# A change to a kernel

A Trainium2 kernel in Tile. Each change is traced through the code before it is run; then its result is given, and at the end why.

## The inputs

From the reference program:

~~~python
D_MODEL = 2048
BATCH = 1
SEQ = 256
DEPTH = 2
N_MEM = 256
NUM_MIXERS = 2
N_A = (DEPTH + 1) // 2
N_B = DEPTH // 2
MIX_WIDTH = (3 * D_MODEL) // 4
XA_HEADS = 4
XA_WIDTH = D_MODEL - MIX_WIDTH
XA_DIM = XA_WIDTH // XA_HEADS
HGRN_HEAD_DIM = 128
HGRN_HEADS = MIX_WIDTH // HGRN_HEAD_DIM
GLA_HEADS = 4
GLA_KEY_WIDTH = MIX_WIDTH // 2
GLA_DK = GLA_KEY_WIDTH // GLA_HEADS
GLA_DV = MIX_WIDTH // GLA_HEADS
GLA_GATE_RANK = 16
GLA_GATE_NORMALIZER = 16.0
CHUNK = 64
D_FF = ((8 * D_MODEL // 3 + 255) // 256) * 256
EPS = 1e-6
HGRN_IN = 4 * MIX_WIDTH + XA_WIDTH
GLA_IN = 2 * GLA_KEY_WIDTH + 2 * MIX_WIDTH + GLA_GATE_RANK + XA_WIDTH
kernel_name = "hgrn2_gla_interleaved_memxattn_trunk"
_drawn_inputs = setup_inputs
def setup_inputs(seed: int = 0) -> dict:
    key = jax.random.key(seed)
    ks = jax.random.split(key, 20)
    f32 = jnp.float32
    def nrm(k, shape, scale):
        return jax.random.normal(k, shape, f32) * scale
    def gain(k, shape):
        return 1.0 + 0.02 * jax.random.normal(k, shape, f32)
    return {
        "x": jax.random.normal(ks[0], (BATCH, SEQ, D_MODEL), f32),
        "mem": jax.random.normal(ks[1], (BATCH, N_MEM, D_MODEL), f32),
        "norm_mix": gain(ks[2], (DEPTH, D_MODEL)),
        "norm_ffn": gain(ks[3], (DEPTH, D_MODEL)),
        "norm_mem": gain(ks[4], (D_MODEL,)),
        "norm_final": gain(ks[5], (D_MODEL,)),
        "hgrn_w_in": nrm(ks[6], (N_A, D_MODEL, HGRN_IN), D_MODEL ** -0.5),
        "hgrn_lb_logits": nrm(ks[7], (N_A, MIX_WIDTH), 0.5),
        "hgrn_onorm": gain(ks[8], (N_A, HGRN_HEAD_DIM)),
        "gla_w_in": nrm(ks[9], (N_B, D_MODEL, GLA_IN), D_MODEL ** -0.5),
        "gla_w_gk": nrm(ks[10], (N_B, GLA_GATE_RANK, GLA_KEY_WIDTH), GLA_GATE_RANK ** -0.5),
        "gla_b_gk": nrm(ks[11], (N_B, GLA_KEY_WIDTH), 0.01),
        "gla_onorm": gain(ks[12], (N_B, GLA_DV)),
        "w_mem_kv": nrm(ks[13], (DEPTH, D_MODEL, 2 * XA_WIDTH), D_MODEL ** -0.5),
        "w_out": nrm(ks[14], (DEPTH, D_MODEL, D_MODEL), D_MODEL ** -0.5),
        "w_gate_up": nrm(ks[15], (DEPTH, D_MODEL, 2 * D_FF), D_MODEL ** -0.5),
        "w_down": nrm(ks[16], (DEPTH, D_FF, D_MODEL), D_FF ** -0.5),
    }
def setup_inputs(seed=0):
    import zlib
    import numpy as np
    out = dict(_drawn_inputs(seed))
    spreads = {}
    factors = {'norm_ffn': 2.727,
     'norm_mem': 8.0,
     'norm_final': 7.528,
     'hgrn_onorm': 4.132,
     'gla_b_gk': 25.355,
     'gla_onorm': 40.937}
    for name, (base, spread) in spreads.items():
        noise = np.random.default_rng([zlib.crc32(name.encode()), seed]).standard_normal(out[name].shape)
        drawn = base * np.exp(spread * noise) if base else spread * noise
        out[name] = __import__('jax').numpy.asarray(drawn.astype(out[name].dtype))
    for name, factor in factors.items():
        out[name] = (out[name] * factor).astype(out[name].dtype)
    return out
~~~

## The kernel

This version passes the check below. Parts that the changes do not touch are left out, as marked.

~~~python
from contextlib import ExitStack
import numpy as np
import concourse.bass as bass
import concourse.tile as tile
from concourse import mybir
from concourse._compat import with_exitstack
F32 = mybir.dt.float32
F32R = mybir.dt.float32r
BF16 = mybir.dt.bfloat16
U8 = mybir.dt.uint8
AF = mybir.ActivationFunctionType
ALU = mybir.AluOpType
AX = mybir.AxisListType
P = 128
T = 256
NT = T // P
D = 2048
KT = D // P
NQ = KT // 4
MIX = 1536
XA = 512
XH = 4
DFF = 5632
GR = 16
DK = 192
DV = 384
EPS = 1e-6
LEVELS = (1, 2, 4, 8, 16, 32, 64)
@with_exitstack
def trunk_kernel(ctx: ExitStack, tc: tile.TileContext, x, mem, norm_mix, norm_ffn, norm_mem,
# ... lines 31 to 33 left out
    const = ctx.enter_context(tc.tile_pool(name="const", bufs=1))
    wts = ctx.enter_context(tc.tile_pool(name="wts", bufs=1))
    away = ctx.enter_context(tc.tile_pool(name="away", bufs=1, space=bass.MemoryType.DRAM))
    opp = ctx.enter_context(tc.tile_pool(name="opp", bufs=8))
    work = ctx.enter_context(tc.tile_pool(name="work", bufs=1))
    small = ctx.enter_context(tc.tile_pool(name="small", bufs=4))
    psum = ctx.enter_context(tc.tile_pool(name="psum", bufs=8, space=bass.MemoryType.PSUM))
    def bank(name):
        return psum.tile([P, 512], F32, tag="bank", name=name)
    mm_ps = aux_ps = bank
    ident = const.tile([P, P], F32, name="ident")
# ... lines 45 to 47 left out
    for q, tg in enumerate(("F", "K", "Q", "sc")):
        mtok.append(work.tile([P, NT, 512], F32, tag=tg, name=f"mtok{q}"))
    def load_mem(q):
        nc.sync.dma_start(out=mtok[q], in_=mem_v[:, :, q * 512:(q + 1) * 512])
    load_mem(0)
    mrow = work.tile([P, P], F32, tag="T", name="mrow")
    nc.gpsimd.memset(mrow, 0.0)
    nc.sync.dma_start(out=mrow[0:KT, :], in_=norm_mem.rearrange("(k p) -> k p", p=P))
    prow = work.tile([P, P], F32, tag="scx", name="prow")
    nc.gpsimd.memset(prow, 0.0)
    h = const.tile([P, NT, D], F32, name="h")
    mask = const.tile([P, len(LEVELS) + 1, 64], U8, name="mask")
    mhalf = const.tile([P, 32], F32, name="mhalf")
    nc.vector.memset(mhalf, -0.5)
    gm = const.tile([P, KT], F32, name="gm")
# ... lines 63 to 65 left out
    pv = const.tile([P, P], F32, name="pv")
# ... lines 67 to 72 left out
    lbt = const.tile([P, 4, 12], F32, name="lbt")
    lb = lbt[:, 2, :]
    oml = lbt[:, 3, :]
    def load_x(i):
        x_v = x[0].rearrange("(t p) d -> p t d", p=P)
        nc.sync.dma_start(out=h[:, :, i * 512:(i + 1) * 512], in_=x_v[:, :, i * 512:(i + 1) * 512])
    def load_params():
# ... lines 80 to 91 left out
        maskf = work.tile([P, len(LEVELS) + 1, 64], F32, tag="Q", name="maskf")
# ... lines 93 to 104 left out
    class Engine:
        kept = False
        def __init__(self, engine):
            self.engine = engine
            self.last = self.hold = None
        def __getattr__(self, name):
            func = getattr(self.engine, name)
            def issue(*args, **kwargs):
                ins = func(*args, **kwargs)
                if Engine.kept:
                    tc.keep_in_program_order(ins)
                elif self.hold:
                    tc.add_manual_dep(ins.ins, self.hold, mybir.DependencyInfo(
                        mybir.DependencyClass.NoSync, mybir.DependencyReason.DATA), reason="held")
                self.hold, self.last = None, ins.ins.name
                return ins
            return issue
    pe, ve, ac = Engine(nc.tensor), Engine(nc.vector), Engine(nc.scalar)
    def here():
        return [(e, e.last) for e in (ve, ac)]
    def held(behind, func, *args):
        for e, last in behind:
            e.hold = last
        return func(*args)
    waiting = []
    def due(key, work):
        waiting.append((key, len(waiting), work))
        waiting.sort(key=lambda w: w[0])
    def mark(key):
        while waiting and waiting[0][0] <= key:
            waiting.pop(0)[2]()
    def rstd(ss, n, dim, name):
        v = small.tile([P, 8], F32, tag="rv", name=f"{name}_v")
        r = small.tile([P, 8], F32, tag="rr", name=f"{name}_r")
        ve.tensor_scalar(out=v[:, 0:n], in0=ss, scalar1=1.0 / dim, scalar2=EPS, op0=ALU.mult, op1=ALU.add)
        nc.gpsimd.tensor_tensor(out=r[:, 0:n], in0=v[:, 0:n], in1=mhalf[:, 0:n], op=ALU.pow)
        return r
    def square_sum(src, acc, name):
        junk = work.tile([P, 512], BF16, tag="junk", name=f"junk_{name}")
        ac.activation(out=junk[:, 0:src.shape[1]], in_=src, func=AF.Square, accum_out=acc)
    class Quad:
        def __init__(self, tag, name):
            self.h = opp.tile([P, 4, T], F32R, tag=tag, name=f"{name}h")
            self.l = opp.tile([P, 4, T], F32R, tag=tag, name=f"{name}l")
        def x(self, k, t):
            return self.h[:, k, t * P:(t + 1) * P], self.l[:, k, t * P:(t + 1) * P]
        def put(self, k, n, ps, gain=None):
            ho = self.h[:, k:k + n, :].rearrange("p k t -> p (k t)")
            lo = self.l[:, k:k + n, :].rearrange("p k t -> p (k t)")
            if gain is None:
                ac.activation(out=ho, in_=ps, func=AF.Copy)
                ve.tensor_tensor(out=lo, in0=ps, in1=ho.bitcast(F32), op=ALU.subtract)
            else:
                ac.activation(out=ho, in_=ps, func=AF.Copy, scale=gain)
                ve.scalar_tensor_tensor(out=lo, in0=ps, scalar=gain, in1=ho.bitcast(F32),
                                               op0=ALU.mult, op1=ALU.subtract)
    def transposes(srcs, name):
        ps = aux_ps(name)
        turns(ps, [src(t) for src in srcs for t in range(NT)])
        return ps
    def turns(ps, srcs):
        for i, src in enumerate(srcs):
            pe.matmul(ps[:, i * P:(i + 1) * P], src, ident, start=i == 0, stop=i == len(srcs) - 1,
                             is_transpose=True, skip_group_check=True)
    def make_quad(quad, src, gains, same=False):
        for j in range(2):
            ps = transposes([lambda t, k=2 * j + i: src(k, t) for i in range(2)], f"tp_{quad.h.name}{j}")
            if gains is None or same:
                quad.put(2 * j, 2, ps, gains(0) if gains else None)
            else:
                for i in range(2):
                    quad.put(2 * j + i, 1, ps[:, i * T:(i + 1) * T], gains(2 * j + i))
        return quad
    pending = []
    def later(*pieces):
        pending.extend(pieces)
    def step():
        if pending:
            piece = pending.pop(0)
            if piece:
                piece()
    def flush():
        while pending:
            step()
    n_w = [0]
    def side(shape, name):
        return wts.tile(shape, F32, tag="parts", name=name, bufs=6)
    def new_raw():
        i = n_w[0]
        n_w[0] += 1
        return i, wts.tile([P, 4, 512], F32, tag="raw", name=f"raw{i}", bufs=3)
    def split(src, name, by=2):
        n, m = src.shape[1:]
        if n == 1:
            both = wts.tile([P, 2, 1, 512], F32R, tag="part", name=f"parts{name}", bufs=2)
        else:
            both = wts.tile([P, 2, 2, 512], F32R, tag="parts", name=f"parts{name}", bufs=6)
        for k in range(0, n, by):
            j = min(k + by, n)
            ac.copy(out=both[:, 0, k:j, 0:m], in_=src[:, k:j, :])
            ve.tensor_tensor(out=both[:, 1, k:j, 0:m], in0=src[:, k:j, :],
                                    in1=both[:, 0, k:j, 0:m].bitcast(F32), op=ALU.subtract)
        return [(both[:, 0, k, 0:m], both[:, 1, k, 0:m]) for k in range(n)]
    def weights(w, k0, nk, c0, n):
        i, raw = new_raw()
        m = 1 if i == 0 else nk
        for j in range(0, nk, m):
            nc.sync.dma_start(out=raw[:, j:j + m, 0:n],
                              in_=w[(k0 + j) * P:(k0 + j + m) * P, c0:c0 + n].rearrange("(k p) c -> p k c", p=P))
        return [p for k in range(0, nk, 2) for p in split(raw[:, k:k + 2, 0:n], f"{i}_{k}", 1 if i == 0 else 2)]
# ... lines 215 to 250 left out
    PAIRS = "SSOSSOSB"
    HOMES = (("hq", "hq"),) * 4 + (("F", "K"), ("T", "sc"), ("Q", None), ("v", "gate"))
    FACTORS = {"S": ("x10", "x00", "x01", "x11", "s", "d0", "u", "z"), "O": ("x10", "x00", "x01", "x11", "d0", "d1"),
               "B": ("x10", "x00", "x01", "x11", "s", "d0", "u", "z", "d1")}
    class Forms:
        def __init__(self, p, name):
# ... lines 257 to 260 left out
            if tl is None:
                both = work.tile([P, 2, n, P], F32R, tag=th, name=f"{name}hl")
                self.h, self.l = both[:, 0], both[:, 1]
            else:
                pool = opp if th == "hq" else work
                self.h = pool.tile([P, n, P], F32R, tag=th, name=f"{name}h")
                self.l = pool.tile([P, n, P], F32R, tag=tl, name=f"{name}l")
            self.name = name
        def get(self, name):
            i = self.names.index(name)
            return self.h[:, i, :], self.l[:, i, :]
        def put(self, ps, gains):
            g = work.tile([P, 8, P], F32, tag="stg", name=f"{self.name}g", bufs=2)
# ... lines 274 to 277 left out
            def parts(i, j, n):
                ac.copy(out=self.h[:, i:i + n, :], in_=g[:, j:j + n, :])
                tt(out=self.l[:, i:i + n, :], in0=g[:, j:j + n, :], in1=self.h[:, i:i + n, :].bitcast(F32), op=ALU.subtract)
# ... lines 281 to 293 left out
    TIMES = {"S": (1,) * 7, "O": (0, 2, 2, 2, 2, 0, 0), "H": (0, 2, 2, 2, 1, 0, 1)}
    def load_pair(raw, w, p, c0, c1, n):
        if n_w[0] == 1:
            for k, j, c in ((0, 0, c0), (0, 1, c1), (1, 3, c0), (1, 2, c1)):
                nc.sync.dma_start(out=raw[:, j, 0:n], in_=w[(2 * p + k) * P:(2 * p + k + 1) * P, c:c + n])
            return
        for j, c in ((slice(0, 4, 3), c0), (slice(1, 3), c1)):
            nc.sync.dma_start(out=raw[:, j, 0:n],
                              in_=w[2 * p * P:(2 * p + 2) * P, c:c + n].rearrange("(k p) c -> p k c", p=P))
    def seven(i, raw, between=None):
# ... lines 304 to 307 left out
        if between:
            between()
        tt(out=raw[:, 0:2, :], in0=raw[:, 0:4:2, :], in1=raw[:, 1:2, :].broadcast_to([P, 2, n]), op=ALU.subtract)
        tt(out=raw[:, 2, :], in0=raw[:, 2, :], in1=raw[:, 0, :], op=ALU.add)
        tt(out=raw[:, 3, :], in0=raw[:, 3, :], in1=raw[:, 2, :], op=ALU.subtract)
        t5, t7 = split(raw[:, 0:2, :], f"{i}c")
        t6, t4 = split(raw[:, 2:4, :], f"{i}d")
        return {1: ("x00", b00), 2: ("x01", b10), 3: ("z", b11), 4: ("x11", t4), 5: ("s", t5), 6: ("u", t6), 7: ("d0", t7)}
    def further(g):
        tt = ve.tensor_tensor
        ve.scalar_tensor_tensor(out=g[:, 4, :], in0=g[:, 1, :], scalar=-1.0, in1=g[:, 3, :], op0=ALU.mult, op1=ALU.subtract)
        tt(out=g[:, 5, :], in0=g[:, 0, :], in1=g[:, 1, :], op=ALU.subtract)
        tt(out=g[:, 6, :], in0=g[:, 3, :], in1=g[:, 5, :], op=ALU.subtract)
        tt(out=g[:, 7, :], in0=g[:, 2, :], in1=g[:, 6, :], op=ALU.subtract)
    class Pair:
        MORE = ("s", "d0", "u", "z")
        def __init__(self, name, more):
            self.main = opp.tile([P, 2, 4, P], F32R, tag="hq", name=f"{name}x")
            self.more = opp.tile([P, 2, 4, P], F32R, tag="tq", name=f"{name}m") if more else None
            self.name = name
        def x(self, k, t):
            return self.main[:, 0, 2 * k + t, :], self.main[:, 1, 2 * k + t, :]
        def get(self, name):
            if name in self.MORE:
                i = self.MORE.index(name)
                return self.more[:, 0, i, :], self.more[:, 1, i, :]
            return self.x(int(name[2]), int(name[1]))
        def put(self, ps, gains):
            v = ps.rearrange("p (a t) -> p a t", t=P)
            if self.more is None:
                for k in range(2):
                    a = slice(2 * k, 2 * k + 2)
                    ac.activation(out=self.main[:, 0, a, :], in_=v[:, a, :], func=AF.Copy, scale=gains[k])
                    ve.scalar_tensor_tensor(out=self.main[:, 1, a, :], in0=v[:, a, :], scalar=gains[k],
                                                   in1=self.main[:, 0, a, :].bitcast(F32), op0=ALU.mult, op1=ALU.subtract)
                return
            g = work.tile([P, 8, P], F32, tag="stg", name=f"{self.name}g", bufs=2)
            for k in range(2):
                a = slice(2 * k, 2 * k + 2)
                ac.activation(out=g[:, a, :], in_=v[:, a, :], func=AF.Copy, scale=gains[k])
            further(g)
            for part, j in ((self.main, 0), (self.more, 4)):
                ac.copy(out=part[:, 0], in_=g[:, j:j + 4, :])
                ve.tensor_tensor(out=part[:, 1], in0=g[:, j:j + 4, :], in1=part[:, 0].bitcast(F32), op=ALU.subtract)
    class Pairs:
        def __init__(self, a, b):
            self.pairs = a, b
        def x(self, k, t):
            return self.pairs[k // 2].x(k % 2, t)
    class More:
        def __init__(self, quad, j, tag, name):
            self.x = lambda k, t: quad.x(2 * j + k, t)
            a = slice(2 * j, 2 * j + 2)
            g = work.tile([P, 8, P], F32, tag="stg", name=f"{name}g", bufs=2)
            ve.tensor_tensor(out=g[:, 0:4, :], in0=quad.h[:, a, :].bitcast(F32).rearrange("p k (t c) -> p (k t) c", c=P),
                             in1=quad.l[:, a, :].bitcast(F32).rearrange("p k (t c) -> p (k t) c", c=P), op=ALU.add)
            further(g)
            self.more = (opp if tag == "hq" else work).tile([P, 2, 4, P], F32R, tag=tag, name=f"{name}m")
            ac.copy(out=self.more[:, 0], in_=g[:, 4:8, :])
            ve.tensor_tensor(out=self.more[:, 1], in0=g[:, 4:8, :], in1=self.more[:, 0].bitcast(F32), op=ALU.subtract)
        def get(self, name):
            if name in Pair.MORE:
                i = Pair.MORE.index(name)
                return self.more[:, 0, i, :], self.more[:, 1, i, :]
            return self.x(int(name[2]), int(name[1]))
    class Half:
        def __init__(self, quads, p):
            self.x = lambda k, t: quads[p // 2].x(p % 2 * 2 + k, t)
    def project_two(pairs, plan, w, c0, c1, n, name, give, view=lambda ps: ps, onto=None, prep=None, behind=None):
        ps, out = {}, []
        if any(c.isdigit() for c in plan):
            order, plan = [int(c) for c in plan[::2]], plan[1::2]
        else:
            sevens, plains = iter(range(len(PAIRS))), iter(range(plan.count("S"), len(PAIRS)))
            order = [next(sevens if c == "S" else plains) for c in plan]
        left = {b: plan.count("S") * (b < 8) + 2 * plan.count("-") * (b in (2, 3, 4, 8)) for b in range(1, 9)}
        def product(b, left_factor, right):
            first = b not in ps
            if first:
                ps[b] = bank(f"{name}p{b}")
            left[b] -= 1
            (xh, xl), (hi, lo) = left_factor, right
            acc = ps[b][:, 0:n]
            pe.matmul(acc, xh, hi, start=first, stop=False)
            pe.matmul(acc, xh, lo, start=False, stop=False)
            pe.matmul(acc, xl, hi, start=False, stop=left[b] == 0)
        def add(to, b, other):
            ve.tensor_tensor(out=to, in0=view(ps[b][:, 0:n]), in1=other, op=ALU.add)
        def early():
            l, r = give()
            out.extend((l(0), l(1), r(0), r(1)))
            s0, s1, e1, e0 = out
            ac.copy(out=s0, in_=view(ps[1][:, 0:n]))
            add(e1, 6, s0)
            add(s1, 7, e1)
            add(e0, 5, s1)
            add(e1, 5, e1)
            if onto:
                for to, part in zip(onto, out):
                    ve.tensor_tensor(out=to, in0=to, in1=part, op=ALU.add)
                out[:] = onto
        for at, (p, kind) in enumerate(zip(order, plan)):
            if prep:
                prep(at)
            i, raw = new_raw()
            if kind == "S":
                load_pair(raw, w, p, c0, c1, n)
                todo = held(behind, seven, i, raw[:, :, 0:n]) if behind else seven(i, raw[:, :, 0:n])
                last = at == plan.rindex("S")
                for b in (1, 6, 7, 5, 2, 4, 3) if last else (3, 2, 1, 5, 7, 6, 4):
                    product(b, pairs[p].get(todo[b][0]), todo[b][1])
                if last and at == len(plan) - 1:
                    early()
                elif len(pending) > MANY:
                    step()
                continue
            load_pair(raw, w, p, c0, c1, n)
            b00, b01 = split(raw[:, 0:2, 0:n], f"{i}a", 2 if i else 1)
            b11, b10 = split(raw[:, 2:4, 0:n], f"{i}b")
            if at > 0 and at == plan.rindex("S") + 1:
                early()
            for k, (lf, rt) in enumerate(((b00, b01), (b10, b11))):
                step()
                for b, t, right_factor in ((2, 0, lf), (4, 1, lf), (8, 1, rt), (3, 0, rt)):
                    if b == 8 and len(pending) > MANY:
                        step()
                    product(b, pairs[p].x(k, t), right_factor)
        for to, b in zip(out, (2, 4, 3, 8)):
            add(to, b, to)
    def project_halves(forms, kinds, w, c0, c1, name, key, keep):
        left = {b: sum(TIMES[kind][b - 1] for kind in kinds) for b in range(1, 8)}
        ps = {}
        def product(b, left_factor, right):
            first = b not in ps
            if first:
                ps[b] = bank(f"{name}p{b}")
            left[b] -= 1
            (xh, xl), (hi, lo) = left_factor, right
            pe.matmul(ps[b], xh, hi, start=first, stop=False)
            pe.matmul(ps[b], xh, lo, start=False, stop=False)
            pe.matmul(ps[b], xl, hi, start=False, stop=left[b] == 0)
        for p, kind in enumerate(kinds):
            Engine.kept = keep <= p
            i, raw = new_raw()
            load_pair(raw, w, p, c0, c1, 512)
            x = forms[p].get
            last = p == len(PAIRS) - 1
            if kind == "S":
                todo = seven(i, raw, lambda: mark(key + p))
                for b in (1, 2, 6, 7, 5, 4, 3) if last else (1, 3, 2, 5, 7, 6, 4):
                    product(b, x(todo[b][0]), todo[b][1])
            else:
                b00, b01 = split(raw[:, 0:2, :], f"{i}a")
                mark(key + p)
                b11, b10 = split(raw[:, 2:4, :], f"{i}b")
                todo = [[(2, "x00", b00), (5, "x10", b01), (4, "x10", b00), (3, "d0", b01)]]
                if kind == "O":
                    todo.append([(2, "x01", b10), (5, "x11", b11), (4, "x11", b10), (3, "d1", b11)])
                else:
                    ve.tensor_tensor(out=raw[:, 3, :], in0=raw[:, 3, :], in1=raw[:, 2, :], op=ALU.subtract)
                    e1, = split(raw[:, 3:4, :], f"{i}c")
                    todo.append([(2, "x01", b10), (3, "x01", b11), (7, "x11", b11), (4, "x11", e1)])
                todo = [m for ms in zip(*todo) for m in ms] if last else todo[0] + todo[1]
                for b, f, right in todo:
                    product(b, x(f), right)
            step()
        return ps
    SEVEN = 3
    MANY = 12
    def h_quad(hq, q, gain, ss, name, queue=later, sevens=SEVEN):
        for t in range(NT):
            square_sum(h[:, t, q * 512:(q + 1) * 512], ss[:, t, q:q + 1], f"{name}{q}{t}")
        def turn():
            both = []
            for p in (2 * q, 2 * q + 1):
                both.append(Pair(f"{name}{p}", p < sevens))
                ps = transposes([lambda t, c=(2 * p + k) * P: h[:, t, c:c + P] for k in range(2)], f"tp_{name}{p}")
                both[-1].put(ps, [gain[:, 2 * p + k:2 * p + k + 1] for k in range(2)])
            hq[q] = Pairs(*both)
            hq.setdefault("pairs", {}).update({2 * q: both[0], 2 * q + 1: both[1]})
        queue(turn)
    def h_forms(forms, n, gain, ss, name):
        for t in range(NT):
            square_sum(h[:, t, n * 512:(n + 1) * 512], ss[:, t, n:n + 1], f"{name}{n}{t}")
        def turn(p):
            forms[p] = Forms(p, f"{name}{p}")
            ps = aux_ps(f"tp_{name}{p}")
            turns(ps, [h[:, t, (2 * p + k) * P:(2 * p + k + 1) * P] for t, k in ((1, 0), (0, 0), (0, 1), (1, 1))])
            forms[p].put(ps, [gain[:, 2 * p + k:2 * p + k + 1] for k in range(2)])
        later(lambda: turn(2 * n), lambda: turn(2 * n + 1))
    def h_scale(ss, name):
        red = small.tile([P, NT], F32, tag="hred", name=f"{name}_red")
        ve.reduce_sum(out=red, in_=ss, axis=AX.X)
        return rstd(red, NT, D, name)
    def new_ss(name):
        return small.tile([P, NT, NQ], F32, tag="hss", name=name)
    def add_h(ps, c0, n):
        for t in range(NT):
            hs = h[:, t, c0:c0 + n]
            ve.tensor_tensor(out=hs, in0=ps[t][:, 0:n], in1=hs, op=ALU.add)
    MEM = ("0-1-2-4-3S5S6-7-", "0-1-2-4-3S5S6-7-")
    def more_of(quads, p, tag, name, behind=None):
        pairs = quads["pairs"]
        pairs[p] = held(behind, More, quads[p // 2], p % 2, tag, name) if behind else More(quads[p // 2], p % 2, tag, name)
    def quad_pairs(quads):
        quads["pairs"] = {p: Half(quads, p) for p in range(len(PAIRS))}
    memq = {}
    quad_pairs(memq)
    def prep_mem(at):
        seen = [int(c) // 2 for c in MEM[0][:2 * at:2]]
        p = int(MEM[0][2 * at])
        q = p // 2
        if q not in seen:
            if q > 0:
                load_mem(q)
            memq[q] = make_quad(Quad("tq", f"mem{q}"), lambda k, t: mtok[q][:, t, k * P:(k + 1) * P],
                                lambda k: g_mem[:, 4 * q + k:4 * q + k + 1])
            for p in (2 * q, 2 * q + 1):
                if f"{p}S" in MEM[0]:
                    later(None, lambda p=p: more_of(memq, p, "hq", f"mem{p}"))
        if at >= 4:
            load_x(at - 4)
    def mem_scale():
        mss = small.tile([P, NT, 4], F32, tag="mss", name="mss", bufs=1)
        for q in range(NQ):
            for t in range(NT):
                square_sum(mtok[q][:, t, :], mss[:, t, q:q + 1], f"m{q}{t}")
        mred = small.tile([P, NT], F32, tag="mred", name="mred", bufs=1)
        ve.reduce_sum(out=mred, in_=mss, axis=AX.X)
        return rstd(mred, NT, D, "rm")
    kT, vm = [], []
    for l in range(2):
        kv = side([P, 2, XH * T], f"kv{l}")
        kT.append(kv[:, 0, :].rearrange("p (h t) -> p h t", t=T))
        vm.append(kv[:, 1, :].rearrange("p (m c) -> p m c", c=XA))
        ks = work.tile([P, NT, XA], F32, tag="stg", name=f"ks{l}", bufs=2)
        project_two(memq["pairs"], MEM[l], w_mem_kv[l], 0, XA, XA, f"m{l}",
                    lambda: [lambda t: ks[:, t, :], lambda t: vm[l][:, t, :]], prep=prep_mem if l == 0 else None)
        if l == 0:
            rm = mem_scale()
            load_params()
            hq, ss, first_turns = {}, new_ss("ss_x"), []
            for q in range(NQ):
                h_quad(hq, q, g_mix[0], ss, "hx", later if q > 1 else first_turns.append)
        for d in (ks, vm[l]):
            for t in range(NT):
                ac.activation(out=d[:, t, :], in_=d[:, t, :], func=AF.Copy, scale=rm[:, t:t + 1])
        def turn_keys(l=l, ks=ks):
            for j in range(2):
                tp = transposes([lambda t, c=2 * j + i: ks[:, t, c * P:(c + 1) * P] for i in range(2)], f"tk{l}{j}")
                ve.tensor_copy(kT[l][:, 2 * j:2 * j + 2, :].rearrange("p h t -> p (h t)"), tp)
        later(turn_keys)
    kv_out = away.tile([P, 2, XH * T], F32, name="kv_out")
    later(lambda: nc.scalar.dma_start(out=kv_out, in_=kv))
    def attention(l, ps, r, yq):
        xs = work.tile([P, NT, XA], F32, tag="stg", name=f"xs{l}", bufs=2)
        for t in range(NT):
            for c0, src in ps[t]:
                ac.activation(out=xs[:, t, c0:c0 + src.shape[1]], in_=src, func=AF.Copy, scale=r[:, t:t + 1])
        scale = float(P) ** -0.5
        st = {}
        def turn_queries():
            st["xT"] = xT = work.tile([P, XH, T], F32, tag="Q", name=f"xT{l}")
            for j in range(2):
                tp = transposes([lambda t, c=2 * j + i: xs[:, t, c * P:(c + 1) * P] for i in range(2)], f"tx{l}{j}")
                ve.tensor_copy(xT[:, 2 * j:2 * j + 2, :].rearrange("p h t -> p (h t)"), tp)
        def softmax(t):
            xT = st["xT"]
            prob = st["prob", t] = work.tile([P, XH, T], F32, tag="FK"[t], name=f"prob{l}{t}")
            mx, nb, sm, rs = [small.tile([P, XH], F32, tag=tg, name=f"{tg}{l}{t}") for tg in ("mx", "nb", "sm", "rs")]
            for j in range(2):
                sp = aux_ps(f"as{l}{t}{j}")
                for i in range(2):
                    pe.matmul(sp[:, i * T:(i + 1) * T], xT[:, 2 * j + i, t * P:(t + 1) * P],
                                     kT[l][:, 2 * j + i, :], start=True, stop=True)
                ve.tensor_reduce(out=mx[:, 2 * j:2 * j + 2], in_=sp.rearrange("p (h m) -> p h m", h=2),
                                        axis=AX.X, op=ALU.max)
                ve.tensor_scalar(out=nb[:, 2 * j:2 * j + 2], in0=mx[:, 2 * j:2 * j + 2],
                                        scalar1=-scale, scalar2=None, op0=ALU.mult)
                for i in range(2):
                    c = 2 * j + i
                    ac.activation(out=prob[:, c, :], in_=sp[:, i * T:(i + 1) * T], func=AF.Exp,
                                         scale=scale, bias=nb[:, c:c + 1], accum_out=sm[:, c:c + 1])
            ve.reciprocal(out=rs, in_=sm)
            for c in range(XH):
                ve.tensor_scalar(out=prob[:, c, :], in0=prob[:, c, :],
                                        scalar1=rs[:, c:c + 1], scalar2=None, op0=ALU.mult)
        def turn_probs(m):
            pT = st["pT", m] = work.tile([P, XH, T], F32, tag=("T", "sc")[m], name=f"pT{l}{m}")
            for j in range(2):
                tp = transposes([lambda t, c=2 * j + i: st["prob", t][:, c, m * P:(m + 1) * P] for i in range(2)],
                                f"ap{l}{m}{j}")
                ve.tensor_copy(pT[:, 2 * j:2 * j + 2, :].rearrange("p h t -> p (h t)"), tp)
        def mix():
            quad = yq[3] = Quad("tq", f"y{l}_3")
            for j in range(2):
                op = aux_ps(f"ao{l}{j}")
                for i in range(2):
                    c = 2 * j + i
                    for m in range(2):
                        pe.matmul(op[:, i * T:(i + 1) * T], vm[l][:, m, c * P:(c + 1) * P],
                                         st["pT", m][:, c, :], start=m == 0, stop=m == 1)
                quad.put(2 * j, 2, op)
        later(turn_queries, None, lambda: softmax(0), lambda: softmax(1), None,
              lambda: turn_probs(0), lambda: turn_probs(1), mix)
    def decays(st, F, name):
        n = F.shape[1]
        tots = work.tile([P, n * T], F32, tag="T", name=f"T{name}")
        st["T"] = {1: F.rearrange("p n t -> p (n t)")}
        at = 0
        for m in LEVELS[:-1]:
            tv = st["T"][m].rearrange("p (b o) -> p b o", o=2)
            nb = n * T // (2 * m)
            st["T"][2 * m] = tots[:, at:at + nb]
            ve.tensor_tensor(out=st["T"][2 * m], in0=tv[:, :, 0], in1=tv[:, :, 1], op=ALU.mult)
            at += nb
    def put_queries(st, Q, n0, n, ps, scale):
        v = ps.rearrange("p (n c o) -> p n c o", n=n, o=2)
        qv = Q[:, 0, n0:n0 + n, :].rearrange("p n (c o) -> p n c o", o=2)
        t2 = st["T"][2].rearrange("p (n c) -> p n c", c=T // 2)[:, n0:n0 + n, :]
        ac.activation(out=qv[:, :, :, 0], in_=v[:, :, :, 0], func=AF.Copy, scale=scale)
        for i in range(n):
            ac.activation(out=Q[:, 1, n0 + i, :].rearrange("p (b o m) -> p b o m", o=2, m=2)[:, :, 1, :],
                                 in_=v[:, i, :, 1].rearrange("p (b m) -> p b m", m=2), func=AF.Copy, scale=scale)
        ve.scalar_tensor_tensor(out=qv[:, :, :, 1], in0=v[:, :, :, 1], scalar=scale, in1=t2,
                                       op0=ALU.mult, op1=ALU.mult)
    def gated_scores(st, heads, name):
        nh = len(heads)
        ng = NT * nh
        def place(at, cols, i, ps, m):
            rows, n = ps.shape[0], at.shape[1]
            nb = 64 // m
            ve.copy_predicated(
                out=at[0:rows].rearrange("p g (b o m) -> p g b o m", o=2, m=m)[:, :, :, cols, :],
                mask=mask[0:rows, i, :].rearrange("p (b m) -> p b m", m=m).unsqueeze(1).broadcast_to([rows, n, nb, m]),
                data=ps.rearrange("p g (b m) -> p g b m", m=m))
        def grow(m):
            Q, K = st["Q"], st["K"]
            nb = K.shape[1] * T // (2 * m)
            tv = st["T"][m].rearrange("p (b o) -> p b o", o=2)
            qv = Q[:, 0, :, :].rearrange("p n (b o m) -> p (n b) o m", o=2, m=m)[:, :, 1 if m > 1 else 0, :]
            kv = K.rearrange("p n (b o m) -> p (n b) o m", o=2, m=m)[:, :, 0, :]
            ve.tensor_tensor(out=qv, in0=qv, in1=tv[:, :, 0].unsqueeze(2).broadcast_to([P, nb, m]), op=ALU.mult)
            ve.tensor_tensor(out=kv, in0=kv, in1=tv[:, :, 1].unsqueeze(2).broadcast_to([P, nb, m]), op=ALU.mult)
        def score(ps, f, t, q, i, parts, n=P):
            pe.matmul(ps[0:n], st["K"][:, f, t * P:t * P + n], q, start=i == 0, stop=i == len(parts) - 1)
        def even_diagonal():
            sc = st["sc"] = work.tile([P, ng, P], F32, tag="sc", name=f"sc{name}")
            nc.gpsimd.memset(sc, 0.0)
            ps = aux_ps(f"sd{name}").rearrange("p (g c) -> p g c", c=64)
            for t in range(NT):
                for a, parts in enumerate(heads):
                    for i, f in enumerate(parts):
                        q = st["Q"][:, 0, f, t * P:(t + 1) * P].rearrange("p (c o) -> p c o", o=2)[:, :, 0]
                        score(ps[:, t * nh + a, :], f, t, q, i, parts)
            place(sc, 0, 0, ps[:, 0:ng, :], 1)
            grow(1)
        def pairs():
            sc = st["sc"]
            for t in range(NT):
                ps = aux_ps(f"sp{name}{t}").rearrange("p (g x c) -> p g x c", x=2, c=64)
                for a, parts in enumerate(heads):
                    for i, f in enumerate(parts):
                        q = st["Q"][:, :, f, t * P:(t + 1) * P].rearrange("p x (b o m) -> p x b o m", o=2, m=2)[:, :, :, 1, :]
                        score(ps[:, a, :, :].rearrange("p x (b m) -> p x b m", m=2), f, t, q, i, parts)
                place(sc[:, t * nh:(t + 1) * nh, :], 1, 1, ps[:, 0:nh, 1, :], 1)
                place(sc[:, t * nh:(t + 1) * nh, :], 1, 2, ps[:, 0:nh, 0, :], 2)
            grow(2)
        def level(li):
            m = LEVELS[li]
            keys = max(P - m, 96)
            ps = aux_ps(f"sl{name}{m}").rearrange("p (g c) -> p g c", c=64)
            for t in range(NT):
                for a, parts in enumerate(heads):
                    for i, f in enumerate(parts):
                        q = st["Q"][:, 0, f, t * P:(t + 1) * P].rearrange("p (b o m) -> p b o m", o=2, m=m)[:, :, 1, :]
                        score(ps[:, t * nh + a, :].rearrange("p (b m) -> p b m", m=m), f, t, q, i, parts, keys)
            place(st["sc"], 1, 1 + li, ps[0:keys, 0:ng, :], m)
            grow(m)
        def across():
            scx = st["scx"] = work.tile([P, nh, P], F32, tag="scx", name=f"scx{name}")
            px = aux_ps(f"px{name}")
            for a, parts in enumerate(heads):
                for i, f in enumerate(parts):
                    score(px[:, a * P:(a + 1) * P], f, 0, st["Q"][:, 0, f, P:T], i, parts)
            ac.copy(out=scx.rearrange("p a t -> p (a t)"), in_=px[:, 0:nh * P])
        return [even_diagonal, None, pairs, None, lambda: level(2), lambda: level(3), None, lambda: level(4),
                lambda: level(5), None, lambda: level(6), across]
    def readout(st, a, nh, t, v, ops):
        sc, scx = st["sc"], st["scx"]
        if t == 0:
            pe.matmul(ops, sc[:, a, :], v(0), start=True, stop=True)
        else:
            pe.matmul(ops, scx[:, a, :], v(0), start=True, stop=False)
            pe.matmul(ops, sc[:, nh + a, :], v(1), start=False, stop=True)
    def hgrn_group(w, g, hq, r, yq):
        st = {}
        def stages(plan, *what):
            dst = []
            def give():
                for c0, name, func in what:
                    tag, bufs = ("stg", 2) if name in "fq" else (name, 1)
                    dst.append(work.tile([P, NT, 512], F32, tag=tag, name=f"{name}s{g}", bufs=bufs))
                return [lambda t, d=d: d[:, t, :] for d in dst]
# ... lines 712 to 717 left out
        def turn_f():
            F = work.tile([P, 4, T], F32, tag="F", name=f"F{g}")
            K = st["K"] = work.tile([P, 4, T], F32, tag="K", name=f"K{g}")
            for j in range(2):
                tp = transposes([lambda t, c=2 * j + i: fs[:, t, c * P:(c + 1) * P] for i in range(2)], f"tf{g}{j}")
                for i in range(2):
                    c = 2 * j + i
                    ve.tensor_scalar(out=F[:, c, :], in0=tp[:, i * T:(i + 1) * T],
                                            scalar1=oml[:, 4 * g + c:4 * g + c + 1],
                                            scalar2=lb[:, 4 * g + c:4 * g + c + 1], op0=ALU.mult, op1=ALU.add)
            ve.tensor_scalar(out=K, in0=F, scalar1=-1.0, scalar2=1.0, op0=ALU.mult, op1=ALU.add)
            decays(st, F, f"h{g}")
        def turn_q():
            Q = st["Q"] = work.tile([P, 2, 4, T], F32, tag="Q", name=f"Q{g}")
            for j in range(2):
                tp = transposes([lambda t, c=2 * j + i: qs[:, t, c * P:(c + 1) * P] for i in range(2)], f"tq{g}{j}")
                put_queries(st, Q, 2 * j, 2, tp, 1.0)
        def read():
            for t in range(NT):
# ... lines 737 to 739 left out
                ss = small.tile([P, 4], F32, tag="oss", name=f"oss{g}{t}")
# ... lines 741 to 747 left out
        def turn_y():
            yq[g] = make_quad(Quad("tq", f"y0_{g}"), lambda k, t: gate[:, t, k * P:(k + 1) * P], lambda k: g_ho, same=True)
# ... lines 750 to 753 left out
    def hgrn(hq, r, yq):
        w = hgrn_w_in[0]
        later(*first_turns)
        ps = project(hq, (2, 3, 0, 1), w, 4 * MIX, XA, "hx")
        attention(0, [[(0, ps[t])] for t in range(NT)], r, yq)
        for g in range(3):
            hgrn_group(w, g, hq, r, yq)
    def gla_pair(w, pr, dec, decay, hq, r, yq):
        kw = MIX // 2
        st = {}
        def turn_k():
            decays(st, dec[pr], f"g{pr}")
            K = st["K"] = work.tile([P, 4, T], F32, tag="K", name=f"GK{pr}")
            for j in range(2):
                tp = transposes([lambda t, i=i: ks[:, t, j, i * P:(i + 1) * P] for i in range(2)], f"tgk{pr}{j}")
                ac.copy(out=K[:, 2 * j:2 * j + 2, :].rearrange("p h t -> p (h t)"), in_=tp)
        def turn_q():
            Q = st["Q"] = work.tile([P, 2, 4, T], F32, tag="Q", name=f"GQ{pr}")
            for j in range(2):
                tp = transposes([lambda t, i=i: qs[:, t, j, i * P:(i + 1) * P] for i in range(2)], f"tgq{pr}{j}")
                put_queries(st, Q, 2 * j, 2, tp, float(DK) ** -0.5)
        def read(a):
            hd = 2 * pr + a
            for t in range(NT):
                po = aux_ps(f"gpo{hd}{t}")
                readout(st, a, 2, t, lambda s: v[a][:, s, :], po[:, 0:DV])
                ss = small.tile([P, 4], F32, tag="oss", name=f"goss{hd}{t}")
                square_sum(po[:, 0:DV], ss[:, 0:1], f"go{hd}{t}")
                ro = rstd(ss[:, 0:1], 1, DV, f"gro{hd}{t}")
                ve.scalar_tensor_tensor(out=gate[a][:, t, :], in0=po[:, 0:DV], scalar=ro[:, 0:1],
                                               in1=gate[a][:, t, :], op0=ALU.mult, op1=ALU.mult)
        def turn_y(a):
            hd = 2 * pr + a
            for i in range(3):
                f = 3 * hd + i
                q, k = divmod(f, 4)
                if k == 0:
                    yq[q] = Quad("tq", f"y1_{q}")
                tp = transposes([lambda t: gate[a][:, t, i * P:(i + 1) * P]], f"ty1_{f}")
                yq[q].put(k, 1, tp[:, 0:T], g_go[:, i:i + 1])
        dst = []
        def give():
            for name in "kq":
                dst.append(work.tile([P, NT, 2, T], F32, tag="stg", name=f"gs{name}{pr}", bufs=2))
                nc.gpsimd.memset(dst[-1][:, :, :, DK:T], 0.0)
            return [lambda t, d=d: d[:, t, :, 0:DK] for d in dst]
# ... lines 800 to 810 left out
        for a in range(2):
            def give():
                for dst, tag in ((gate, "gate"), (v, "v")):
                    dst.append(work.tile([P, NT, DV], F32, tag=tag, name=f"g{tag}{pr}{a}"))
                return [lambda t, d=d[a]: d[:, t, :] for d in (gate, v)]
# ... lines 816 to 821 left out
    def gla(hq, r, yq):
# ... lines 823 to 839 left out
        def turn_low():
            tp = transposes([lambda t: low[:, t, :]], "tlow")
            ve.tensor_copy(lowT, tp[:, 0:T])
        def decay(pr):
            F = dec[pr] = work.tile([P, 4, T], F32, tag="F", name=f"GF{pr}")
            ab = work.tile([P, 4, T], F32, tag="stg", name=f"ab{pr}", bufs=2)
# ... lines 846 to 867 left out
    PARTS = ((0,), (1, 2), (3, 4), (5, 6), (7, 8), (9, 10))
    KINDS = ("SHOSHOSO", "HHOSSOSO", "SHOSSOSO", "SSOSSOHS", "SSOSSOSS")
    WHEN = (dict(sums=101, gate=101, turn=((102, 103), (104, 105)), back=(13, 101)),
# ... lines 871 to 873 left out
    def ffn(l, forms, r, after, tail=None):
        sq = {}
        def up_block(b):
# ... lines 877 to 880 left out
            def sums():
                got["e"] = e = work.tile([P, NT, 512], F32, tag="stg", name=f"e{l}_{b}", bufs=2)
                got["s"] = s = work.tile([P, NT, 512], F32, tag="stg", name=f"s{l}_{b}", bufs=2)
                e0, e1, s0, s1 = e[:, 0, :], e[:, 1, :], s[:, 0, :], s[:, 1, :]
                ac.copy(out=e0, in_=ps[1])
                for out, p, q in ((s0, 2, e0), (e1, 6, e0), (s1, 7, e1), (e1, 5, e1), (e0, 5, s1),
                                  (s1, 4, s1), (e1, 3, e1)):
                    ve.tensor_tensor(out=out, in0=ps[p], in1=q, op=ALU.add)
            def gate():
                e, s = got["e"], got["s"]
                for t in range(NT):
                    ac.activation(out=s[:, t, :], in_=s[:, t, :], func=AF.Silu, scale=r[:, t:t + 1])
                for t in range(NT):
                    ve.scalar_tensor_tensor(out=s[:, t, :], in0=e[:, 1 - t, :], scalar=r[:, t:t + 1], in1=s[:, t, :],
                                            op0=ALU.mult, op1=ALU.mult)
            def turn(j):
                if j == 0:
                    sq[b] = Quad("tq", f"s{l}_{b}")
                got[j] = transposes([lambda t, c=(2 * j + i) * P: got["s"][:, t, c:c + P] for i in range(2)],
                                    f"tp_{sq[b].h.name}{j}")
# ... lines 901 to 917 left out
            def give_back():
                for t in range(NT):
                    ac.copy(out=hs[:, t, :], in_=ps[t])
# ... lines 921 to 932 left out
    OUT = "4-5-2-0S6S7-3S1-"
    flush()
    r = h_scale(ss, "rx")
    for l in range(2):
# ... lines 937 to 943 left out
        def y_done():
            flush()
            turned[:] = [here()]
        def one(n, order):
            ps = project(yq, order, w_out[l], 512 * n, 512, f"wo{l}_{n}", prep=lambda q: n == 0 and q == 2 and y_done())
            add_h(ps, 512 * n, 512)
# ... lines 950 to 953 left out
        def give():
            parts.extend(work.tile([P, NT, 512], F32, tag="stg", name=f"wo{l}_{n}s", bufs=2) for n in range(2))
            return [lambda t, d=d: d[:, t, :] for d in parts]
# ... lines 957 to 968 left out
        else:
            gf = []
            def close(n, t):
                hs = h[:, t, n * 512:(n + 1) * 512]
                square_sum(hs, ss[:, t, n:n + 1], f"fin{n}{t}")
                if n < NQ - 1:
                    ve.tensor_tensor(out=hs, in0=hs, in1=gf[-1][:, n % 2 * 512:(n % 2 + 1) * 512], op=ALU.mult)
            def last(n):
                if n % 2 == 0:
                    gf.append(work.tile([P, 1024], F32, tag="stg", name=f"gf{n}", bufs=2))
                    nc.scalar.dma_start(out=gf[-1], in_=norm_final[n * 512:n * 512 + 1024].partition_broadcast(P))
                for t in range(NT):
                    close(n, t)
            out_v = out[0].rearrange("(t p) d -> p t d", p=P)
            def tail(t, ps):
# ... lines 984 to 986 left out
                red = small.tile([P, NT], F32, tag="hred", name=f"fin_red{t}")
# ... lines 988 to 1000 left out
_INS = ['x', 'mem', 'norm_mix', 'norm_ffn', 'norm_mem', 'norm_final', 'hgrn_w_in', 'hgrn_lb_logits',
        'hgrn_onorm', 'gla_w_in', 'gla_w_gk', 'gla_b_gk', 'gla_onorm', 'w_mem_kv', 'w_out',
        'w_gate_up', 'w_down']
_OUTS = [((1, T, D), 'float32')]
def _constants():
    ident = np.eye(P, dtype=np.float32)
    mask = np.zeros((P, len(LEVELS) + 1, 64), np.float32)
    for c in range(64):
        mask[2 * c, 0, c] = 1
        mask[2 * c:2 * c + 2, 1, c] = 1
        for i, m in enumerate(LEVELS[1:]):
            b = c // m
            mask[2 * b * m:(2 * b + 1) * m, 2 + i, c] = 1
    return {'ident': ident, 'mask': mask}
def kernel(**inputs):
# ... lines 1016 to 1020 left out
    for name, a in {**given, **_constants()}.items():
        arrays[f"in_{name}_dram"] = a
        args.append(nc.dram_tensor(f"in_{name}_dram", a.shape, mybir.dt.from_np(a.dtype), kind="ExternalInput").ap())
    for i, (shape, dtype) in enumerate(_OUTS):
        dt = mybir.dt.from_np(np.dtype(dtype))
        args.append(nc.dram_tensor(f"out_{i}_dram", shape, dt, kind="ExternalOutput").ap())
# ... lines 1027 to 1031 left out
~~~

## The check

Each version is built for the chip and then run in the instruction-level simulator with its race detector on. The run must end, and the outputs must be finite and agree with the reference within bounds. A version can fail by a data race, a semaphore race, a deadlock, NaN or inf, wrong values, a read of memory that it has not written, or a refusal by the build. The simulator fills memory that was never written with NaN and refuses most reads of bytes that still belong to an earlier tile. Tile gives a tile its slot at its first write; tiles of one tag take their slots in the order in which the code first writes them, while other ready work may be reordered; a deadlock over slots is found when the kernel is built.

## Change 1, to the kernel above

~~~diff
--- before.py
+++ after.py
@@ -505,7 +505,7 @@
         for t in range(NT):
             hs = h[:, t, c0:c0 + n]
             ve.tensor_tensor(out=hs, in0=ps[t][:, 0:n], in1=hs, op=ALU.add)
-    MEM = ("0-1-2-4-3S5S6-7-", "0-1-2-4-3S5S6-7-")
+    MEM = ("0-1-2-4-6-5S3S7-", "0-1-2-4-6-5S3S7-")
     def more_of(quads, p, tag, name, behind=None):
         pairs = quads["pairs"]
         pairs[p] = held(behind, More, quads[p // 2], p % 2, tag, name) if behind else More(quads[p // 2], p % 2, tag, name)
~~~

### Trace

1. The single hunk changes both `MEM` strings from order 0,1,2,4,3,5,6,7 with kinds `----SS--` to order 0,1,2,4,6,5,3,7 with kinds `-----SS-`. It touches the order in `project_two`, the timing of `prep_mem`, the `later` queue, tags "tq", "hq", "stg", "raw", "parts" and "bank".

2. Counts. `plan.count("S")` stays 2 and `plan.count("-")` stays 6, and each pair 0 to 7 appears once. `left` is unchanged: 2 for b in 1,5,6,7; 14 for 2,3,4; 12 for 8. `start=first` and `stop=left[b] == 0` follow from `ps` and `left`, not from position, and eight products still take eight banks. `plan.rindex("S")` is 6, so `early()` fires at at=7 by `at == plan.rindex("S") + 1`, after both S trips have completed banks 1,5,6,7. The closing `add(to, b, to)` finds `out` filled.

3. `prep_mem`, layer 0. `seen` holds the quads of earlier positions. at=0 builds q0, at=1 nothing, at=2 builds q1 and queues `None, more_of(3)`. at=3 (p=4) builds q2 and queues `None, more_of(5)`. at=4 (p=6) builds q3, with no S pair. Positions 5,6,7 need q2, q1, q3, all built. `Half.x` looks up `quads[p // 2]` at call time, so each quad exists at first use. `load_x(at - 4)` still runs for 0 to 3 at positions 4 to 7.

4. Are pairs 5 and 3 `More` objects before `pairs[p].get` is called? Each plain trip calls `step()` twice, after `prep(at)`. at=2: pops None, then `more_of(3)`. at=3: pops None, then `more_of(5)`. at=4: empty queue. Pair 5 at at=5 and pair 3 at at=6 both find `get`. This assumes no earlier entries in `pending`; none is printed, and the old order needed pair 3 by at=4 and pair 5 by at=5, deadlines no later than the new ones (5 by at=5, 3 by at=6). Emission points of both `More` objects are the same as before.

5. `More(quads[p // 2], p % 2, ...)` gives j=1 for both pairs, reading `quad.h[:, 2:4, :]` and `quad.l`, written by `make_quad` in the same position's prep. The set of S pairs {3,5} is unchanged, so only the order of accumulation in PSUM differs, a rounding-level effect.

6. Does the earlier `load_mem(3)` read or write out of turn? It moves from at=6 to at=4, ahead of `load_x(0)`. `mtok[3]` has tag "sc", bufs 1; the next printed "sc" tile is `pT` in `attention`, far later. The transposes read `mtok[3]` after its DMA through the tile dependency, and `mem_scale` reads it after the projection. Lines 45 to 47, 63 to 65 and 67 to 72, where `mem_v` and `g_mem` may be set up, are left out; q0 already uses `g_mem` at at=0.

7. PSUM slots, layer 0. Could the transposes starve? Old: q3 was built at at=6 with eight banks allocated, but `early()` comes after prep there, so the transposes needed a ninth bank? `prep(6)` asks for `aux_ps` while ps 2,4,8,3,1,5,7,6 exist. Recount of the old kinds: "0-1-2-4-3S5S6-7-" has S at 4 and 5, q3 at at=6. A transposing bank would wait on release of bank 1, whose reader `ac.copy(out=s0...)` in `early()` depends only on S products and on `ks`, so ready work reorders and frees it. This agrees with the passing code. New: q3 is built at at=4 with only 2,4,8,3 live, leaving four free banks; S trips then fill all eight, with no `aux_ps` request after in this `project_two`.

8. PSUM slots, layer 1. Layer 1's first products need banks released by layer 0's `early()` and closing adds. Pending at entry: turns for q=2,3 and `turn_keys`, three pieces. They pop at at=0 (two) and at=1 (one), before any S trip, with at most four product banks live. `len(pending) > MANY` is false, so nothing steps in the S trips.

9. SBUF tags. "tq": four quads take 8 slots of `bufs=8`, merely earlier; the turns for q=2,3 make Pairs 4 to 7, `p < sevens` false, so no "tq". "hq": two `More` plus four Pairs, 6 of 8. "stg" (bufs 2): first writes are g3, g5, `ks0` (now at=7), then `ks1`; each g is released after its split. `ks0` is read by `turn_keys` at layer 1's at=1, before `ks1` at at=7. "parts": `kv0` takes one of six slots at layer 0's `early()`, later than before; during layer 1's S trips `kv0` is held and a trip needs at most four split tiles of the remaining five; `kv1` is first written at at=7, after `b00..b10` splits. The head of `seven` is left out.

10. No fault follows from the printed lines. The riskiest access is `pairs[5].get` and `pairs[3].get` in the S trips, closed by the `step()` calls at at=3 and at=2; `early()` placement is closed by `at == plan.rindex("S") + 1`. A slot deadlock is the remote alternative. The version should pass.

Verdict before the run: it passes the check (chance of passing: 90 in 100).

### Result

The version passed the check.

## Why change 1 passed

A near version deadlocked:

~~~text
DeadlockException: Deadlock detected!
Tile tp_mem3h_3890_391 (needed by I-392, InstMatmult from kernel.py::113) is waiting for a slot of tag 'bank' of pool 'psum' (bufs=8); all of that tag's slots are held by m0p1_369, m0p2_132, m0p3_144, m0p4_136, m0p5_373, m0p6_381, m0p7_377, m0p8_140.
Tile raw11_721 (needed by I-722, InstDMACopy from kernel.py::301) is waiting for a slot of tag 'raw' of pool 'wts' (bufs=3); all of that tag's slots are held by raw10_688, raw8_566, raw9_643.
If the tiles on a line above must be live at the same time, raise bufs= for their tag or give some of them another tag.
  line 1027, in kernel: with tile.TileContext(nc) as tc:
~~~

From that version to this one:

~~~diff
--- before.py
+++ after.py
@@ -506,5 +506,5 @@
             hs = h[:, t, c0:c0 + n]
             ve.tensor_tensor(out=hs, in0=ps[t][:, 0:n], in1=hs, op=ALU.add)
-    MEM = ("0-1-2-4-3-5S6-7S", "0-1-2-4-5S3-7S6-")
+    MEM = ("0-1-2-4-6-5S3S7-", "0-1-2-4-6-5S3S7-")
     def more_of(quads, p, tag, name, behind=None):
         pairs = quads["pairs"]
~~~

The tight resource is tag "bank" (`bufs=8`). `project_two` opens banks 2, 4, 8, 3 on its first plain trip and 1, 5, 7, 6 on its first S trip. `prep_mem` asks for two more bank tiles for each quad's transposes, so at least one slot must come free.

The rule comes from the code and the message: a quad's transposes must find a free bank, or a holder that can be released without that quad.

In `"0-1-2-4-6-5S3S7-"` quad 3 is built at at=4 (`6-`), with four product banks open, before the S trips at 5 and 6. No later position builds a quad.

In the near version, `"0-1-2-4-3-5S6-7S"` puts `5S` at at=5, so all eight banks are held. At at=6 `tp_mem3h_3890_391` asks for a ninth, and the message lists `m0p1` to `m0p8` as holders. Banks 1, 5, 6, 7 still await `7S`, and 2, 3, 4, 8 await `6-`; both pairs come from quad 3. That closes the cycle. The `raw11_721` wait is likely layer 1's loads backing up behind it. The build gave no program.

The original order also built quad 3 at at=6, but both S trips were emitted by then, so `early()` could free banks without quad 3.

The pass settles nothing about the chip (not run).

The trace in hindsight. Step 7 decided it: quad 3 "is built at at=4 with only 2,4,8,3 live", and it explained why the original order survives a ninth request.

Step 10 ranked the `get` calls as riskiest and called a slot deadlock "the remote alternative"; the near version shows bank slots are where a reordered `MEM` breaks. Step 4 assumed an empty `pending`, step 6 left `g_mem` to omitted lines, and step 9's "four split tiles" rested on the omitted head of `seven`. The pass shows only that none of these caused a fault in this build and simulator run.

To carry over. When reordering a plan whose accumulators can hold every slot of a PSUM tag, count the open banks at each point where a helper such as `transposes` asks for another. If none is free, check that some holder can finish and be released without that helper's result.
